# A change to a kernel

A Trainium2 kernel in raw Bass. Each change is traced through the code before it is run; then its result is given, and at the end why.

## The inputs

From the reference program:

~~~python
D_MODEL = 1024
BATCH = 1
SEQ = 256
DEPTH = 2
HG_HEADS = 4
HG_W = D_MODEL // 4
HG_DK = HG_W // HG_HEADS
ML_HEADS = 4
ML_W = D_MODEL // 4
ML_DH = ML_W // ML_HEADS
FX_HEADS = 8
FX_W = D_MODEL // 2
FX_DH = FX_W // FX_HEADS
D_MIX = HG_W + ML_W + FX_W
SPLIT_SIZES = (HG_W, HG_W, HG_W, HG_W, ML_W, ML_W, ML_W, ML_HEADS, ML_HEADS, ML_W, FX_W, FX_W, FX_W, FX_HEADS)
D_IN = 4 * HG_W + 4 * ML_W + 2 * ML_HEADS + 3 * FX_W + FX_HEADS
CONV_K = 4
CHUNK = 64
Q_BLOCK = 128
D_FF = ((8 * D_MODEL // 3 + 127) // 128) * 128
N_EXPERTS = 8
TOP_K = 2
D_FF_EXPERT = 7 * D_MODEL // 2
EXPERT_BLOCK = 256
N_DENSE = (DEPTH + 1) // 2
N_MOE = DEPTH // 2
EPS = 1e-6
kernel_name = "hymba_style_hgrn2_mlstm_fox_moe"
_drawn_inputs = setup_inputs
def setup_inputs(seed: int = 0) -> dict:
    key = jax.random.key(seed)
    ks = jax.random.split(key, 24)
    f32 = jnp.float32
    def nrm(k, shape, scale):
        return jax.random.normal(k, shape, f32) * scale
    return {
        "x": nrm(ks[0], (BATCH, SEQ, D_MODEL), 1.0),
        "attn_norm": 1.0 + nrm(ks[1], (DEPTH, D_MODEL), 0.02),
        "w_in": nrm(ks[2], (DEPTH, D_MODEL, D_IN), D_MODEL ** -0.5),
        "hgrn_lb": nrm(ks[3], (DEPTH, HG_W), 0.5),
        "hgrn_norm": 1.0 + nrm(ks[4], (DEPTH, HG_W), 0.02),
        "mlstm_conv": nrm(ks[5], (DEPTH, CONV_K, 2 * ML_W), CONV_K ** -0.5),
        "mlstm_b_i": nrm(ks[6], (DEPTH, ML_HEADS), 0.1),
        "mlstm_b_f": jnp.linspace(3.0, 6.0, ML_HEADS, dtype=f32)[None, :] + nrm(ks[7], (DEPTH, ML_HEADS), 0.1),
        "mlstm_norm": 1.0 + nrm(ks[8], (DEPTH, ML_W), 0.02),
        "fox_b_f": jnp.linspace(1.0, 6.0, FX_HEADS, dtype=f32)[None, :] + nrm(ks[9], (DEPTH, FX_HEADS), 0.1),
        "w_out": nrm(ks[10], (DEPTH, D_MIX, D_MODEL), D_MIX ** -0.5),
        "ffn_norm": 1.0 + nrm(ks[11], (DEPTH, D_MODEL), 0.02),
        "dense_w_gate": nrm(ks[12], (N_DENSE, D_MODEL, D_FF), D_MODEL ** -0.5),
        "dense_w_up": nrm(ks[13], (N_DENSE, D_MODEL, D_FF), D_MODEL ** -0.5),
        "dense_w_down": nrm(ks[14], (N_DENSE, D_FF, D_MODEL), D_FF ** -0.5),
        "router": nrm(ks[15], (N_MOE, D_MODEL, N_EXPERTS), D_MODEL ** -0.5),
        "moe_w_gate": nrm(ks[16], (N_MOE, N_EXPERTS, D_MODEL, D_FF_EXPERT), D_MODEL ** -0.5),
        "moe_w_up": nrm(ks[17], (N_MOE, N_EXPERTS, D_MODEL, D_FF_EXPERT), D_MODEL ** -0.5),
        "moe_w_down": nrm(ks[18], (N_MOE, N_EXPERTS, D_FF_EXPERT, D_MODEL), D_FF_EXPERT ** -0.5),
        "final_norm": 1.0 + nrm(ks[19], (D_MODEL,), 0.02),
    }
def setup_inputs(seed=0):
    import zlib
    import numpy as np
    out = dict(_drawn_inputs(seed))
    spreads = {}
    factors = {'hgrn_norm': 7.991,
     'mlstm_b_i': 64.0,
     'mlstm_norm': 4.786,
     'final_norm': 22.561,
     'ffn_norm': 2.864}
    for name, (base, spread) in spreads.items():
        noise = np.random.default_rng([zlib.crc32(name.encode()), seed]).standard_normal(out[name].shape)
        drawn = base * np.exp(spread * noise) if base else spread * noise
        out[name] = __import__('jax').numpy.asarray(drawn.astype(out[name].dtype))
    for name, factor in factors.items():
        out[name] = (out[name] * factor).astype(out[name].dtype)
    return out
~~~

## The kernel

This version passes the check below. Parts that the changes do not touch are left out, as marked.

~~~python
from contextlib import ExitStack
import concourse.bass as bass
# ... lines 3 to 8 stand in the diff
AX = mybir.AxisListType
EPS = 1e-6
BIG = 1e30
BANK = 512
def kernel_body(nc, x, attn_norm, w_in, hgrn_lb, hgrn_norm, mlstm_conv, mlstm_b_i,
# ... lines 14 to 16 left out
    _, SEQ, D = x.shape
    DEPTH = w_in.shape[0]
    T = SEQ // P
    KD = D // P
    HW = hgrn_norm.shape[1]
    FW = D - 2 * HW
    DH = 64
    NH = HW // DH
# ... lines 25 to 27 left out
    NE = router.shape[2]
# ... lines 29 to 38 left out
    SLABS = [[(HF0, HW), (HQ0, HW)], [(MQ0, 2 * HW)], [(FQ0, FW)], [(FK0, FW)], [(FV0, FW)],
             [(MV0, HW), (MO0, HW)], [(HI0, 2 * HW)]]
    FEATURE_MAJOR = [True, True, True, True, False, False, False]
    NHALF = 2 * len(SLABS)
    STEPS = NHALF - 2
# ... lines 44 to 60 stand in the diff
            return ctx.enter_context(nc.sbuf_tensor(name, shape, dt))
        def sem(name):
            return ctx.enter_context(nc.semaphore(name))
        ps = [ctx.enter_context(nc.psum_tensor(f"bank{i}", [P, BANK], F32)) for i in range(8)]
# ... lines 65 to 72 stand in the diff
        PT = last_slot[:, 3072:4096]
        OM = last_slot[:, 0:1024].rearrange("p (t h d) -> p t h d", t=T, h=2 * NH)
        SQ = last_slot[:, 1024:2048].rearrange("p (t h d) -> p t h d", t=T, h=2 * NH)
# ... lines 76 to 98 stand in the diff
        MM = sb("MM", [P, 2 * P])
        LM = sb("LM", [P, 8, P])
        SEL = sb("SEL", [NH, NH, P])
        mhalf = sb("mhalf", [P, 2 * NH])
        PR = sb("PR", [68, P])
        PC = sb("PC", [P, 68])
# ... lines 105 to 108 left out
        LB = sb("LB", [P, 5, 2])
# ... lines 110 to 120 left out
        PCa = PC[:, 0:16].rearrange("p (l c) -> p l c", l=DEPTH)
        PCf = PC[:, 16:32].rearrange("p (l c) -> p l c", l=DEPTH)
        PCc = PC[:, 32:64].rearrange("p (l j c) -> p l j c", l=DEPTH, j=CK)
# ... lines 124 to 149 stand in the diff
        s_prT = sem("param_rows_turned")
        s_pc = sem("param_cols_ready")
        s_lb = sem("lower_bound_steps")
# ... lines 153 to 157 left out
        s_xt = sem("normalised_turned")
        s_hT = sem("hT_ready")
        s_res = sem("residual_added")
# ... lines 161 to 189 left out
        s_S = sem("attn_scores")
# ... lines 191 to 223 left out
        s_rt = sem("routing_steps")
        s_rx = sem("routing_exp")
        s_rk = sem("routing_ranks")
# ... lines 227 to 243 stand in the diff
        s_gi = sem("mlstm_g_turned")
        s_fr = sem("residual_final")
# ... lines 246 to 251 stand in the diff
        RT_DIFF = RT_CHOSEN + 1
        block = ctx.enter_context(nc.Block())
        @block.sync
        def _(sp):
            sp.dma_start(X[:, :, :], x[0].rearrange("(t p) d -> p t d", p=P)).then_inc(s_x, 16)
            sp.dma_start(PR[0:16, :], attn_norm.rearrange("l (c p) -> (l c) p", p=P)).then_inc(s_par, 16)
            sp.dma_start(PR[16:32, :], ffn_norm.rearrange("l (c p) -> (l c) p", p=P)).then_inc(s_par, 16)
            sp.dma_start(PR[32:64, :], mlstm_conv.rearrange("l j (c p) -> (l j c) p", p=P)).then_inc(s_par, 16)
            sp.dma_start(PR[64:68, :], hgrn_lb.rearrange("l (c p) -> (l c) p", p=P)).then_inc(s_par, 16)
            for l in range(DEPTH):
                for src, c0, n in ((mlstm_b_i, 0, NH), (mlstm_b_f, NH, NH), (fox_b_f, 2 * NH, NFH)):
                    sp.dma_start(GB[:, l, c0:c0 + n], src[l:l + 1, :].to_broadcast([P, n])).then_inc(s_par, 16)
                wi = w_in[l].rearrange("(k p) n -> p k n", p=P)
                sp.dma_start(WG[:, l, :, 0:2 * NH], wi[:, :, MI0:MI0 + 2 * NH]).then_inc(s_par, 16)
                sp.dma_start(WG[:, l, :, 2 * NH:16], wi[:, :, FF0:FF0 + NFH]).then_inc(s_par, 16)
            def slot(s, k, n):
                return ring[:, s * SLOT:s * SLOT + k * n].rearrange("p (k n) -> p k n", k=k)
            released = {}
            def claim(u):
                if u - RING in released:
                    sp.wait_ge(*released[u - RING])
                return u % RING
            def columns(u, w, pieces):
                s, at = claim(u), 0
# ... lines 276 to 281 left out
            def rows(u, w, r0, n):
                s = claim(u)
                sp.dma_start(slot(s, n // P, D), w[r0:r0 + n, :].rearrange("(j p) n -> p j n", p=P))\
                    .then_inc(w_loaded[s], LOADED)
            for l in range(DEPTH):
                u = unit_base[l]
                for i, pieces in enumerate(SLABS):
                    columns(u + i, w_in[l], pieces)
                    released[u + i] = (s_pp, NHALF * l + 2 * i + 2)
                    if l == 0 and i == 0:
                        for ll in range(DEPTH):
                            sp.dma_start(HNG[:, ll, 0:HW], hgrn_norm[ll:ll + 1, :].to_broadcast([P, HW])).then_inc(s_par, 16)
                            sp.dma_start(HNG[:, ll, HW:], mlstm_norm[ll:ll + 1, :].to_broadcast([P, HW])).then_inc(s_par, 16)
                        sp.dma_start(RW[:, :, :], router[0].rearrange("(k p) e -> p k e", p=P)).then_inc(s_par, 16)
# ... lines 296 to 300 left out
                if l == 0:
                    for c0, n in DCH:
                        columns(u, dense_w_gate[0], [(c0, n)])
                        columns(u + 1, dense_w_up[0], [(c0, n)])
                        rows(u + 2, dense_w_down[0], c0, n)
                        blocks = (c0 + n) // P
# ... lines 307 to 337 stand in the diff
            sp.wait_ge(s_lg, 1)
            sp.dma_start(fgain, final_norm.rearrange("(a d) -> a d", a=1).to_broadcast([P, D])).then_inc(s_fg, 16)
            for t in range(T):
                sp.wait_ge(s_fin, t + 1)
                sp.dma_start(out[0, t * P:(t + 1) * P, :], XN[:, t, :]).then_inc(s_out, 16)
            sp.wait_ge(s_out, 16 * T)
        @block.gpsimd
        def _(pool):
# ... lines 346 to 350 left out
            def select(ap, op, pattern, base, mult, fill):
                pool.wait_ge(s_cst, n[0])
                done(pool.affine_select(out=ap, in_=ap, compare_op=op, fill=fill, base=base,
                                        pattern=pattern, channel_multiplier=mult))
# ... lines 355 to 390 left out
            for l in range(DEPTH):
# ... lines 392 to 395 left out
                for k in range(1, LEVELS):
# ... lines 397 to 402 left out
                    pool.tensor_tensor(KDk[:, k % 2, :], HK[:, :], DX[:, k % 2, :], ALU.mult).then_inc(s_kd, 1)
                pool.wait_ge(s_gr, l + 1)
                pool.tensor_scalar(G2[:, :, NH:, :], G2[:, :, NH:, :], 0.5, 0.5, ALU.mult, ALU.add).then_inc(s_g2, 1)
                pool.wait_ge(s_g2, 2 * l + 1)
                g2 = G2[:, :, :, :].rearrange("p t h d -> p t (h d)")
                pool.tensor_tensor(g2, g2, HNG[:, l, :].unsqueeze(1).to_broadcast([P, T, 2 * HW]), ALU.mult).then_inc(s_g2, 1)
                for t in range(T):
                    pool.wait_ge(s_hs, T * l + t + 1)
                    pool.tensor_scalar(hs[:, 1, t, :], hs[:, 0, t, :], 1.0 / DH, EPS, ALU.mult, ALU.add).then_inc(s_hr0, 1)
# ... lines 412 to 417 stand in the diff
        def _(act):
            def square_sums(i):
                if i == 0:
                    act.wait_ge(s_x, 16)
# ... lines 422 to 429 stand in the diff
                b = ps[i % 2]
                two = b[:, :].rearrange("p (c t) -> p c t", c=2)
                t = i % 2
                if i == 0:
                    act.copy(FZ, b[:, :]).then_inc(s_pe, 1)
                elif i == 1:
                    act.copy(HQ[:, :], b[:, :]).then_inc(s_pe, 1)
                elif i in (2, 3):
                    act.wait_ge(s_pad, l + 1)
                    act.copy(MR[:, 2 * t:2 * t + 2, CK - 1:], two).then_inc(s_pe, 1)
                elif i in (4, 5):
                    act.mul(FQ[:, 2 * t:2 * t + 2, :], two, SCALE).then_inc(s_pe, 1)
                elif i in (6, 7):
                    act.copy(FK[:, 2 * t:2 * t + 2, :], two).then_inc(s_pe, 1)
                elif i in (8, 9):
                    act.copy(FV[:, t, :], b[:, :]).then_inc(s_pe, 1)
                elif i in (10, 11):
                    act.copy(VM[:, t, :, 0:DH], b[:, 0:HW].rearrange("p (h d) -> p h d", h=NH))
                    act.copy(G2[:, t, NH:, :], b[:, HW:].rearrange("p (h d) -> p h d", h=NH)).then_inc(s_pe, 1)
# ... lines 449 to 489 left out
            for l in range(DEPTH):
# ... lines 491 to 501 left out
                else:
                    for c in range(2):
                        ins = act.activation(HK[:, 256 * c:256 * c + 256], NK[:, 256 * c:256 * c + 256], ACT.Exp,
                                             scale=-1.0, bias=LB[:, 3, c:c + 1])
# ... lines 506 to 531 left out
                act.activation(G2[:, :, NH:, :], G2[:, :, NH:, :], ACT.Tanh, scale=0.5).then_inc(s_gr, 1)
                act.wait_ge(s_ho, l + 1)
                act.copy(OM[:, :, 0:NH, :], ps[0][:, :].rearrange("p (t h d) -> p t h d", t=T, h=NH)).then_inc(s_oc, 1)
# ... lines 535 to 543 left out
                act.copy(mixT[:, 0:4, 0:P], ps[3][:, :].rearrange("p (c t) -> p c t", c=4)).then_inc(s_me, 1)
                square_sums(2 * l + 1)
                if l == 0:
                    for i in range(DFF // P):
                        act.wait_ge(s_gu, i + 1)
# ... lines 549 to 575 stand in the diff
        def _(dve):
            def bc(ap, shape):
                return ap.to_broadcast(shape)
            def normalise(i):
                dve.wait_ge(s_rms, i + 1)
                for t in range(T):
                    dve.tensor_scalar(XN[:, t, :], X[:, t, :], st[:, i, 1, t:t + 1], None, ALU.mult).then_inc(s_xn, 1)
            def turned(i, gain):
                for b in range(4):
                    t, c = b // 2, 4 * (b % 2)
                    dve.wait_ge(s_xt, 4 * i + b + 1)
                    dve.tensor_tensor(hT[:, c:c + 4, t * P:(t + 1) * P], ps[b][:, :].rearrange("p (c t) -> p c t", c=4),
                                      bc(gain[:, c:c + 4].unsqueeze(2), [P, 4, P]), ALU.mult).then_inc(s_hT, 1)
            def add_residual(ready):
                for n in range(2):
                    for t in range(T):
                        ready(n, t)
                        xs = X[:, t, n * BANK:(n + 1) * BANK]
                        dve.tensor_tensor(xs, xs, ps[4 + 2 * n + t][:, :], ALU.add).then_inc(s_res, 1)
# ... lines 595 to 667 left out
            for l in range(DEPTH):
# ... lines 669 to 747 left out
                for t in range(T):
# ... lines 749 to 754 left out
                    dve.tensor_tensor(OM[:, t, NH:, :], ps[1 + t][:, 0:NH * 65].rearrange("p (h e) -> p h e", h=NH)[:, :, 0:DH],
                                      bc(dn[:, 1, t, :].unsqueeze(2), [P, NH, DH]), ALU.mult).then_inc(s_oh, 1)
                for t in range(T):
                    dve.wait_ge(s_sq, T * l + t + 1)
                    dve.tensor_reduce(hs[:, 0, t, :], SQ[:, t, :, :], AX.X, ALU.add).then_inc(s_hs, 1)
                for t in range(T):
                    dve.wait_ge(s_hr, T * l + t + 1)
                    dve.wait_ge(s_oh, T * (l + 1))
                    dve.tensor_tensor(OM[:, t, :, :], OM[:, t, :, :], bc(hs[:, 1, t, :].unsqueeze(2), [P, 2 * NH, DH]),
                                      ALU.mult).then_inc(s_on, 1)
                    dve.wait_ge(s_on, T * l + t + 1)
                    dve.wait_ge(s_g2, 2 * l + 2)
                    dve.tensor_tensor(OM[:, t, :, :], OM[:, t, :, :], G2[:, t, :, :], ALU.mult).then_inc(s_og, 1)
                dve.wait_ge(s_mt, T * l + 2)
                dve.tensor_copy(mixT[:, 0:4, P:SEQ], ps[0][:, :].rearrange("p (c t) -> p c t", c=4)).then_inc(s_me1, 1)
                add_residual(lambda n, t: dve.wait_ge(s_wo, 4 * l + 2 * n + t + 1))
                normalise(2 * l + 1)
                turned(2 * l + 1, PCf[:, l, :])
                if l == 0:
                    for i in range(DFF // P):
                        dve.wait_ge(s_sg, i + 1)
                        if i >= 4:
# ... lines 777 to 782 stand in the diff
                step[0] += 1
                dve.wait_ge(s_rt, step[0])
            def row(r):
                return RT[:, r, :].rearrange("p (t e) -> p t e", t=T)
            def top(src, eq, cs, first, v):
# ... lines 788 to 827 left out
            def by_job(dst, src):
                then(dve.tensor_tensor(oh[1], oh[0], bc(src.unsqueeze(1), full), ALU.mult))
                then(dve.tensor_reduce(dst, oh[1], AX.X, ALU.add))
            by_job(JB[:, 2, :], cidx[:, 1, :])
            then(dve.tensor_copy(jobs[:, 0:16], JB[:, 2, :]))
            dve.tensor_copy(jobs[:, 16:17], JB[:, 1, 15:16]).then_inc(s_jl, 1)
# ... lines 834 to 864 stand in the diff
            for t in range(T):
                dve.wait_ge(s_xn, 2 * (2 * DEPTH) + t + 1)
                dve.tensor_tensor(XN[:, t, :], XN[:, t, :], fgain, ALU.mult).then_inc(s_fin, 1)
        @block.tensor
        def _(pe):
            def turn(i):
                for b in range(4):
                    t, c0 = b // 2, 4 * (b % 2)
# ... lines 873 to 875 left out
                    ins.then_inc(s_xt, 1)
            def wslot(s, k, n):
                return ring[:, s * SLOT:s * SLOT + k * n].rearrange("p (k n) -> p k n", k=k)
            def unit(u, k, n):
                pe.wait_ge(w_loaded[u % RING], LOADED * (u // RING + 1))
                return wslot(u % RING, k, n)
            def project(l, i):
# ... lines 883 to 887 left out
                if FEATURE_MAJOR[s]:
                    for f in range(2):
                        c0 = (2 * (i % 2) + f) * P
# ... lines 891 to 921 left out
            def attn_scores(l, g):
                if g == 0:
                    pe.wait_ge(s_e0, 8 * (l + 1))
                    pe.wait_ge(s_pe, NHALF * l + 8)
                    pe.wait_ge(s_ls, 2 * l + 2)
                else:
                    pe.wait_ge(s_ex, 3 * l + g)
                heads = range(NFH) if g == 0 else range(4 * (g - 1), 4 * g)
                w, qt = (P, 0) if g == 0 else (SEQ, 1)
                for h in heads:
                    p, c = h % 2, h // 2
                    r = slice(DH * p, DH * p + DH)
                    o = ps[4 + p][:, (c * w) % BANK:(c * w) % BANK + w]
                    nlf = GA[:, 2, :, 2 * NH + h:2 * NH + h + 1]
                    pe.matmul(o, FQ[r, c, qt * P:(qt + 1) * P], FK[r, c, 0:w], start=True, stop=False)
                    if g:
                        pe.matmul(o[:, P:], nlf[:, 1, :].to_broadcast([P, P]), UO[:, 0:P], start=False, stop=False,
                                  skip_group_check=True)
                    pe.matmul(o[:, w - P:], ident[:, :], NM[:, :], start=False, stop=False, skip_group_check=True)
                    ins = pe.matmul(o, nlf[:, 0, :].to_broadcast([P, P]), UO[:, 0:w], start=False, stop=True)
                ins.then_inc(s_S, 1)
# ... lines 943 to 970 left out
            for l in range(DEPTH):
# ... lines 972 to 983 left out
                pe.matmul(ps[7][:, 36:40], UO[:, 0:P], GA[:, 1, 1, NH:2 * NH], start=False, stop=True).then_inc(s_cb, 1)
                for k in range(STEPS):
# ... lines 986 to 991 left out
                    if k == 2:
# ... lines 993 to 996 left out
                        for h in range(NH):
                            ins = pe.matmul(ps[4 + h // 2][:, (h % 2) * SEQ:(h % 2 + 1) * SEQ], SEL[:, h, :], gT[:, :],
                                            start=True, stop=True)
                        ins.then_inc(s_gb, 1)
                    if k < LEVELS:
# ... lines 1002 to 1012 stand in the diff
                        pe.wait_ge(s_lc, LEVELS * (l + 1))
                        for h in range(NH):
                            c, p = h // 2, h % 2
                            r = slice(DH * p, DH * p + DH)
                            ins = pe.matmul(ps[2 + p][:, c * SEQ:(c + 1) * SEQ], MC[r, 2 + c, 0:P], MC[r, c, :],
# ... lines 1018 to 1066 left out
                if l == 0:
                    NB = DFF // P
                    ub = len(SLABS) + 2
                    def down(i):
# ... lines 1071 to 1091 left out
                    down(NB - 2)
                    down(NB - 1)
            for t in range(T):
                for k in range(KD):
# ... lines 1096 to 1101 stand in the diff
            pe.matmul(ps[7][:, 40:48], UO[:, P:], m[0], start=True, stop=False)
# ... lines 1103 to 1165 stand in the diff
def kernel(**inputs):
    import numpy as _np
    import concourse.bacc as _bacc
# ... lines 1169 to 1176 left out
    shape = _np.shape(inputs['x'])
# ... lines 1178 to 1181 left out
~~~

## The check

Each version is built for the chip and then run in the instruction-level simulator with its race detector on. The run must end, and the outputs must be finite and agree with the reference within bounds. A version can fail by a data race, a semaphore race, a deadlock, NaN or inf, wrong values, a read of memory that it has not written, or a refusal by the build. The simulator fills memory that was never written with NaN and refuses most reads of bytes that still belong to an earlier tile.

## Change 1, to the kernel above

~~~diff
--- before.py
+++ after.py
@@ -3,6 +3,7 @@
 from concourse import mybir
 P = 128
 F32 = mybir.dt.float32
+F32R = mybir.dt.float32r
 I32 = mybir.dt.int32
 ALU = mybir.AluOpType
 ACT = mybir.ActivationFunctionType
@@ -44,17 +45,27 @@
     LEVELS = 9
     SLOT = KD * BANK
     RING = 6
-    ERING = RING + 1
     DCH = [(c, min(BANK, DFF - c)) for c in range(0, DFF, BANK)]
     ECH = [(c, BANK) for c in range(0, FE, BANK)]
     LAYER_UNITS = [len(SLABS) + 2 + 3 * len(DCH), len(SLABS) + 2]
     unit_base = [0, LAYER_UNITS[0]]
     UNITS = sum(LAYER_UNITS)
-    JOB_UNITS = 3 * len(ECH)
-    assert UNITS % RING == 0 and JOB_UNITS % ERING == 0
+    NCH = len(ECH)
+    ORDER = []
+    for c in range(NCH):
+        ORDER += [("gate", c, 0), ("gate", c, 1), ("up", c, 0), ("up", c, 1)]
+        if c:
+            ORDER += [("down", c - 1, 0), ("down", c - 1, 1)]
+    ORDER += [("down", NCH - 1, 0), ("down", NCH - 1, 1)]
+    AT = {piece: q for q, piece in enumerate(ORDER)}
+    NPC = len(ORDER)
+    PIECE = SLOT // 2
+    RAW = 7
+    SPLIT = 3
+    assert UNITS % RING == 0 and NPC % RAW == 0 and NPC % SPLIT == 0
     LOADED = 32
-    PER_JOB = JOB_UNITS // ERING
-    uses_before = [UNITS // RING] * RING + [0]
+    SHARED = 42240
+    MAXJOBS = NE + 2 * SEQ // (P + 1)
     NCAND = 2 * NE
     with ExitStack() as ctx:
         def sb(name, shape, dt=F32):
@@ -65,8 +76,19 @@
         X = sb("X", [P, T, D])
         XN = sb("XN", [P, T, D])
         hT = sb("hT", [P, KD, SEQ])
-        ring = sb("ring", [P, ERING * SLOT])
-        last_slot = ring[:, RING * SLOT:ERING * SLOT]
+        shared = -(-nc.sbuf_base // 32) * 32
+        sb("arena", [P, SHARED])
+        taken = {"layers": 0, "experts": 0}
+        def phase(which, name, shape, dt=F32):
+            at = taken[which]
+            n = 1
+            for d in shape[1:]:
+                n *= d
+            taken[which] = at + (n + 7) // 8 * 8
+            assert taken[which] <= SHARED, (which, name)
+            return nc.alloc_sbuf_tensor_at(name, shape, dt, offset=shared + 4 * at)
+        ring = phase("layers", "ring", [P, RING * SLOT])
+        last_slot = phase("layers", "attention", [P, 4096])
         FQ = last_slot[:, 0:1024].rearrange("p (c t) -> p c t", c=4)
         FK = last_slot[:, 1024:2048].rearrange("p (c t) -> p c t", c=4)
         FV = last_slot[:, 2048:3072].rearrange("p (t n) -> p t n", t=T)
@@ -76,23 +98,23 @@
         XNf = XN[:, :, :].rearrange("p t d -> p (t d)")
         FZ, TMP, LS, NK = (XNf[:, i * 512:(i + 1) * 512] for i in range(4))
         PP = [XNf[:, g * 1024:(g + 1) * 1024] for g in range(2)]
-        HQ = sb("HQ", [P, 512])
-        HK = sb("HK", [P, 512])
-        LF = sb("LF", [P, 512])
-        B = sb("B", [P, 512])
-        DX = sb("DX", [P, 2, 512])
-        QD = sb("QD", [P, 2, 512])
-        KDk = sb("KDk", [P, 2, 512])
-        SC = sb("SC", [P, 2, 4, P])
-        SX = sb("SX", [P, 2, 2, P])
-        HV = sb("HV", [P, T, HW])
-        MC = sb("MC", [P, 4, SEQ])
-        ER = sb("ER", [P, NH * 384])
+        HQ = phase("layers", "HQ", [P, 512])
+        HK = phase("layers", "HK", [P, 512])
+        LF = phase("layers", "LF", [P, 512])
+        B = phase("layers", "B", [P, 512])
+        DX = phase("layers", "DX", [P, 2, 512])
+        QD = phase("layers", "QD", [P, 2, 512])
+        KDk = phase("layers", "KDk", [P, 2, 512])
+        SC = phase("layers", "SC", [P, 2, 4, P])
+        SX = phase("layers", "SX", [P, 2, 2, P])
+        HV = phase("layers", "HV", [P, T, HW])
+        MC = phase("layers", "MC", [P, 4, SEQ])
+        ER = phase("layers", "ER", [P, NH * 384])
         MR = ER[:, 0:4 * (SEQ + 3)].rearrange("p (c t) -> p c t", c=4)
         E = ER[:, :].rearrange("p (c q n) -> p c q n", c=2, q=2)
-        VM = sb("VM", [P, T, NH, DH + 1])
-        G2 = sb("G2", [P, T, 2 * NH, DH])
-        mixT = sb("mixT", [P, KD, SEQ])
+        VM = phase("layers", "VM", [P, T, NH, DH + 1])
+        G2 = phase("layers", "G2", [P, T, 2 * NH, DH])
+        mixT = phase("layers", "mixT", [P, KD, SEQ])
         ident = sb("ident", [P, P])
         UO = sb("UO", [P, 2 * P])
         NM = sb("NM", [P, P])
@@ -124,26 +146,38 @@
         PCl = PC[:, 64:68].rearrange("p (l c) -> p l c", l=DEPTH)
         SG = [XNf[:, i * 256:(i + 1) * 256] for i in range(4)]
         HT = [XNf[:, 1024 + i * 256:1280 + i * 256] for i in range(4)]
-        xeT = MC[:, :, :].rearrange("p a b -> p (a b)").rearrange("p (c s) -> p c s", c=KD)
-        hid = [HV[:, :, :].rearrange("p a b -> p (a b)"), HQ[:, :]]
-        hidT = [HK[:, :], LF[:, :]]
-        ye = mixT[:, 0:4, :].rearrange("p a b -> p (a b)")
-        sil = [DX[:, 0, :], DX[:, 1, :]]
-        selS = mixT[:, 4, :].rearrange("p (t s) -> p t s", t=T)
-        selG = mixT[:, 5, :].rearrange("p (t s) -> p t s", t=T)
-        selGT = mixT[:, 6, :]
+        raw = phase("experts", "raw", [P, RAW, PIECE])
+        high = phase("experts", "high", [P, SPLIT, PIECE], F32R)
+        low = phase("experts", "low", [P, SPLIT, PIECE], F32R)
+        XGh = phase("experts", "XGh", [P, T, D], F32R)
+        XGl = phase("experts", "XGl", [P, T, D], F32R)
+        egain = phase("experts", "egain", [P, D])
+        xeh = phase("experts", "xeh", [P, KD, P], F32R)
+        xel = phase("experts", "xel", [P, KD, P], F32R)
+        sil = phase("experts", "sil", [P, 2, BANK])
+        hid = phase("experts", "hid", [P, 2, BANK])
+        hdh = phase("experts", "hdh", [P, 2, BANK], F32R)
+        hdl = phase("experts", "hdl", [P, 2, BANK], F32R)
+        yeh = phase("experts", "yeh", [P, D], F32R)
+        yel = phase("experts", "yel", [P, D], F32R)
+        selS = phase("experts", "selS", [P, T, P])
+        selR = phase("experts", "selR", [P, T, P], F32R)
+        selT = phase("experts", "selT", [P, SEQ], F32R)
+        gcol = phase("experts", "gcol", [P, T])
+        gslot = phase("experts", "gslot", [P, 1])
         fgain = hT[:, 0:4, :].rearrange("p a b -> p (a b)")
         iota = sb("iota", [P, P])
         cidx = sb("cidx", [P, 2, 16])
-        RT = sb("RT", [P, 12, 16])
+        RT = phase("experts", "RT", [P, 12, 16])
         RV = sb("RV", [P, 8, T])
-        RC = sb("RC", [P, 4, T, 16])
-        OH = QD[:, 0, :].rearrange("p (i n) -> p i n", i=2)
+        RC = phase("experts", "RC", [P, 4, T, 16])
+        OH = phase("experts", "OH", [P, 2, 256])
         JB = sb("JB", [P, 5, 16])
         jobs = sb("jobs", [P, 32], I32)
         s_x = sem("x_loaded")
         s_par = sem("params_loaded")
-        w_loaded = [sem(f"slot{i}_loaded") for i in range(ERING)]
+        w_loaded = [sem(f"slot{i}_loaded") for i in range(RING)]
+        raw_loaded = [sem(f"raw{i}_loaded") for i in range(RAW)]
         s_fg = sem("final_gain_loaded")
         s_out = sem("out_stored")
         s_cst = sem("consts_ready")
@@ -227,17 +261,25 @@
         s_jl = sem("job_list")
         s_sel = sem("job_selection")
         s_gx = sem("job_gathered")
-        s_xe = sem("job_tokens")
-        s_sgT = sem("job_selection_turned")
-        s_sgc = sem("job_selection_copied")
-        s_eg = sem("expert_gate")
-        s_eu = sem("expert_up")
+        s_sT = sem("job_selection_turned")
+        s_sTc = sem("job_selection_copied")
+        s_eg0 = sem("expert_gain_loaded")
+        s_xg = sem("tokens_with_gain")
+        s_xgh = sem("tokens_high")
+        s_xgl = sem("tokens_low")
+        s_hi = sem("piece_high")
+        s_lo = sem("piece_low")
+        s_used = sem("piece_used")
+        s_xh = sem("job_tokens_high")
+        s_xl = sem("job_tokens_low")
         s_es = sem("expert_silu")
         s_eh = sem("expert_hidden")
         s_et = sem("expert_hidden_turned")
-        s_ec = sem("expert_hidden_copied")
-        s_ed = sem("expert_down")
-        s_ey = sem("expert_out_copied")
+        s_hh = sem("expert_hidden_high")
+        s_hl = sem("expert_hidden_low")
+        s_yz = sem("expert_out_cleared")
+        s_yh = sem("expert_out_high")
+        s_yl = sem("expert_out_low")
         s_cz = sem("expert_combined")
         s_ca = sem("expert_added")
         s_me1 = sem("mix_turned_copied_tile1")
@@ -246,6 +288,10 @@
         s_fin = sem("final_scaled")
         def halves(ap, k):
             return ap.rearrange("p (n m) -> p n m", m=2 ** k)
+        def nth_piece(j, q):
+            return NPC * j + q + 1
+        def nth_use(j, q):
+            return NPC * j + q + 1 + SPLIT
         consts = []
         NPAR = 16 * (4 + 5 * DEPTH + 2 * DEPTH + 1)
         RT_CHOSEN = 13
@@ -307,31 +353,29 @@
                         released[u] = released[u + 1] = (s_gu, blocks)
                         released[u + 2] = (s_dd, blocks)
                         u += 3
-            def job_released(i, j):
-                sp.wait_ge((s_eg, s_eu, s_ed)[i % 3], j * len(ECH) + i // 3 + 1)
             def job(j, e):
-                for i in range(JOB_UNITS):
-                    s = i % ERING
-                    c0, n = ECH[i // 3]
-                    if i >= ERING:
-                        job_released(i - ERING, j)
-                    elif not isinstance(j, int):
-                        job_released(i + JOB_UNITS - ERING, j - 1)
-                    elif s < RING:
-                        claim(UNITS + s)
+                for q, (kind, c, h) in enumerate(ORDER):
+                    c0, n = ECH[c]
+                    if q >= RAW or not isinstance(j, int):
+                        sp.wait_ge(s_lo, nth_piece(j, q - RAW))
                     else:
-                        sp.wait_ge(s_res, 12)
-                    if i % 3 < 2:
-                        w = (moe_w_gate, moe_w_up)[i % 3]
-                        src = w[0, bass.ds(e, 1), :, c0:c0 + n].rearrange("o (k p) n -> p (o k) n", p=P)
-                        dst = slot(s, KD, n)
+                        claim(UNITS + q // 2)
+                    if kind == "down":
+                        m = n // 2
+                        src = moe_w_down[0, bass.ds(e, 1), c0 + h * m:c0 + (h + 1) * m, :]
+                        k = m // P
                     else:
-                        src = moe_w_down[0, bass.ds(e, 1), c0:c0 + n, :].rearrange("o (j p) n -> p (o j) n", p=P)
-                        dst = slot(s, n // P, D)
-                    sp.dma_start(dst, src).then_inc(w_loaded[s], LOADED)
+                        m = D // 2
+                        w = moe_w_gate if kind == "gate" else moe_w_up
+                        src = w[0, bass.ds(e, 1), h * m:(h + 1) * m, c0:c0 + n]
+                        k = m // P
+                    sp.dma_start(raw[:, q % RAW, :].rearrange("p (k n) -> p k n", k=k),
+                                 src.rearrange("o (k p) n -> p (o k) n", p=P)).then_inc(raw_loaded[q % RAW], 16)
             job(0, 0)
+            sp.wait_ge(s_res, 12)
+            sp.dma_start(egain[:, :], ffn_norm[DEPTH - 1:DEPTH, :].to_broadcast([P, D])).then_inc(s_eg0, 16)
             sp.wait_ge(s_jl, 1)
-            njobs = sp.value_load(jobs[0:1, 16:17], min_val=2, max_val=NCAND)
+            njobs = sp.value_load(jobs[0:1, 16:17], min_val=2, max_val=MAXJOBS)
             with sp.Fori(1, njobs) as j:
                 e = sp.value_load(jobs[0:1, bass.ds(j, 1)], min_val=0, max_val=NE - 1)
                 job(j, e)
@@ -412,6 +456,10 @@
                     pool.wait_ge(s_hr0, T * l + t + 1)
                     pool.tensor_tensor(hs[:, 1, t, :], hs[:, 1, t, :], mhalf[:, :], ALU.pow).then_inc(s_hr, 1)
                 inv_rms(2 * l + 1)
+            pool.wait_ge(s_eg0, 16)
+            for t in range(T):
+                pool.wait_ge(s_xt, 4 * (2 * DEPTH - 1) + 2 * t + 2)
+                pool.tensor_tensor(XN[:, t, :], XN[:, t, :], egain[:, :], ALU.mult).then_inc(s_xg, 1)
             inv_rms(2 * DEPTH)
         NCONST = consts[0]
         @block.scalar
@@ -422,8 +470,6 @@
                 elif i < 2 * DEPTH:
                     act.wait_ge(s_res, 4 * i)
                 for t in range(T):
-                    if i == 2 * DEPTH:
-                        pass
                     act.activation(XN[:, t, :], X[:, t, :], ACT.Square, accum_out=st[:, i, 0, t:t + 1]).then_inc(s_ss, 1)
             def evacuate(l, i):
                 act.wait_ge(s_pp, NHALF * l + i + 1)
@@ -549,27 +595,50 @@
                         if i >= 4:
                             act.wait_ge(s_ht, i - 3)
                         act.activation(SG[i % 4], ps[i % 4][:, 0:SEQ], ACT.Silu).then_inc(s_sg, 1)
+            def tokens_high(j):
+                for b in range(2):
+                    act.wait_ge(s_gx, 2 * j + b + 1)
+                    act.copy(xeh[:, 4 * b:4 * b + 4, :], ps[2 + b][:, :].rearrange("p (c s) -> p c s", c=4)).then_inc(s_xh, 1)
+            def out_high(j):
+                act.wait_ge(s_sTc, j + 1)
+                for n in range(2):
+                    act.activation(yeh[:, n * BANK:(n + 1) * BANK], ps[4 + n][:, :], ACT.Copy,
+                                   scale=gslot[:, 0:1]).then_inc(s_yh, 1)
+            for t in range(T):
+                act.wait_ge(s_xg, t + 1)
+                act.copy(XGh[:, t, :], XN[:, t, :]).then_inc(s_xgh, 1)
             act.wait_ge(s_rt, RT_DIFF)
             act.activation(RV[:, 3, :], RV[:, 2, :], ACT.Exp).then_inc(s_rx, 1)
+            tokens_high(0)
             act.wait_ge(s_jl, 1)
-            njobs = act.value_load(jobs[0:1, 16:17], min_val=2, max_val=NCAND)
-            NCH = len(ECH)
+            njobs = act.value_load(jobs[0:1, 16:17], min_val=2, max_val=MAXJOBS)
             with act.Fori(0, njobs) as j:
-                act.wait_ge(s_sgT, j + 1)
-                act.copy(selGT, ps[4][:, 0:SEQ]).then_inc(s_sgc, 1)
-                for c in range(NCH):
-                    act.wait_ge(s_eg, j * NCH + c + 1)
-                    if c >= 2:
-                        act.wait_ge(s_eh, j * NCH + c - 1)
-                    act.activation(sil[c % 2], ps[2 * (c % 2)][:, :], ACT.Silu).then_inc(s_es, 1)
-                    if c >= 1:
-                        act.wait_ge(s_et, j * NCH + c)
-                        act.copy(hidT[(c - 1) % 2], ps[6][:, :]).then_inc(s_ec, 1)
-                act.wait_ge(s_et, j * NCH + NCH)
-                act.copy(hidT[(NCH - 1) % 2], ps[6][:, :]).then_inc(s_ec, 1)
-                for n in range(2):
-                    act.wait_ge(s_ed, j * NCH + NCH)
-                    act.copy(ye[:, n * BANK:(n + 1) * BANK], ps[4 + n][:, :]).then_inc(s_ey, 1)
+                for q in range(NPC):
+                    act.wait_ge(raw_loaded[q % RAW], 16 * (NPC // RAW) * j + 16 * (q // RAW + 1))
+                    act.wait_ge(s_used, nth_use(j, q - SPLIT))
+                    act.copy(high[:, q % SPLIT, :], raw[:, q % RAW, :]).then_inc(s_hi, 1)
+                    p = q - (SPLIT - 1)
+                    if q == SPLIT - 1:
+                        act.wait_ge(s_used, nth_use(j, -1))
+                        out_high(j)
+                    if q == 9:
+                        act.wait_ge(s_sT, j + 1)
+                        act.copy(gslot[:, :], ps[7][:, SEQ:SEQ + 1])
+                        act.copy(selT[:, :], ps[7][:, 0:SEQ]).then_inc(s_sTc, 1)
+                    if p >= 0 and ORDER[p][0] == "gate" and ORDER[p][2] == 1:
+                        c = ORDER[p][1]
+                        act.wait_ge(s_used, nth_use(j, p))
+                        if c >= 2:
+                            act.wait_ge(s_eh, NCH * j + c - 1)
+                        act.activation(sil[:, c % 2, :], ps[2 * (c % 2)][:, :], ACT.Silu).then_inc(s_es, 1)
+                        if c:
+                            act.wait_ge(s_et, NCH * j + c)
+                            act.copy(hdh[:, (c - 1) % 2, :], ps[6][:, :]).then_inc(s_hh, 1)
+                act.wait_ge(s_et, NCH * j + NCH)
+                act.copy(hdh[:, (NCH - 1) % 2, :], ps[6][:, :]).then_inc(s_hh, 1)
+                tokens_high(j + 1)
+            act.wait_ge(s_used, nth_use(njobs - 1, NPC - 1))
+            out_high(njobs)
             act.wait_ge(s_fr, 1)
             square_sums(2 * DEPTH)
         @block.vector
@@ -777,6 +846,9 @@
                             dve.wait_ge(s_dd, i - 3)
                         dve.tensor_tensor(HT[i % 4], SG[i % 4], ps[i % 4][:, SEQ:2 * SEQ], ALU.mult).then_inc(s_ht, 1)
                     add_residual(lambda n, t: dve.wait_ge(s_dd, DFF // P))
+            for t in range(T):
+                dve.wait_ge(s_xgh, t + 1)
+                dve.tensor_tensor(XGl[:, t, :], XN[:, t, :], XGh[:, t, :].bitcast(F32), ALU.subtract).then_inc(s_xgl, 1)
             step = [0]
             def then(ins):
                 ins.then_inc(s_rt, 1)
@@ -834,31 +906,68 @@
             for q in range(2):
                 for t in range(T):
                     by_job(RC[:, 2 + q, t, :], RC[:, q, t, :])
+            def select(j):
+                for t in range(T):
+                    slot_of = RC[:, 2, t, bass.ds(j, 1)]
+                    dve.tensor_scalar(selS[:, t, :], iota[:, :], slot_of, None, ALU.is_equal)
+                    dve.tensor_scalar(selR[:, t, :], iota[:, :], slot_of, None, ALU.is_equal)
+                    ins = dve.tensor_copy(gcol[:, t:t + 1], RC[:, 3, t, bass.ds(j, 1)])
+                ins.then_inc(s_sel, 1)
+            def tokens_low(j):
+                for b in range(2):
+                    dve.wait_ge(s_xh, 2 * j + b + 1)
+                    dve.tensor_tensor(xel[:, 4 * b:4 * b + 4, :], ps[2 + b][:, :].rearrange("p (c s) -> p c s", c=4),
+                                      xeh[:, 4 * b:4 * b + 4, :].bitcast(F32), ALU.subtract).then_inc(s_xl, 1)
+            def out_low(j):
+                for n in range(2):
+                    dve.wait_ge(s_yh, 2 * j + n + 1)
+                    v = slice(n * BANK, (n + 1) * BANK)
+                    dve.scalar_tensor_tensor(out=yel[:, v], in0=ps[4 + n][:, :], scalar=gslot[:, 0:1],
+                                             in1=yeh[:, v].bitcast(F32), op0=ALU.mult, op1=ALU.subtract).then_inc(s_yl, 1)
+            def add_results(j, i):
+                n, t = i // 2, i % 2
+                dve.wait_ge(s_cz, 4 * j + i + 1)
+                xs = X[:, t, n * BANK:(n + 1) * BANK]
+                dve.tensor_tensor(xs, xs, ps[7][:, :], ALU.add).then_inc(s_ca, 1)
+            def hidden_low(j, c):
+                dve.wait_ge(s_hh, NCH * j + c + 1)
+                dve.tensor_tensor(hdl[:, c % 2, :], ps[6][:, :], hdh[:, c % 2, :].bitcast(F32), ALU.subtract).then_inc(s_hl, 1)
+            dve.memset(gslot[:, :], 0.0)
+            dve.memset(selT[:, :].bitcast(F32), 0.0).then_inc(s_sTc, 1)
+            dve.wait_ge(s_rt, step[0])
+            select(0)
+            tokens_low(0)
             dve.wait_ge(s_jl, 1)
-            njobs = dve.value_load(jobs[0:1, 16:17], min_val=2, max_val=NCAND)
-            NCH = len(ECH)
+            njobs = dve.value_load(jobs[0:1, 16:17], min_val=2, max_val=MAXJOBS)
             with dve.Fori(0, njobs) as j:
-                for t in range(T):
-                    slot_of = RC[:, 2, t, bass.ds(j, 1)]
-                    gate_of = RC[:, 3, t, bass.ds(j, 1)]
-                    dve.tensor_scalar(selS[:, t, :], iota[:, :], slot_of, None, ALU.is_equal)
-                    ins = dve.tensor_scalar(selG[:, t, :], iota[:, :], slot_of, gate_of, ALU.is_equal, ALU.mult)
-                ins.then_inc(s_sel, 1)
-                for b in range(2):
-                    dve.wait_ge(s_gx, 2 * j + b + 1)
-                    dve.tensor_tensor(xeT[:, 4 * b:4 * b + 4, :], ps[6 + b][:, :].rearrange("p (c s) -> p c s", c=4),
-                                      bc(PCf[:, 1, 4 * b:4 * b + 4].unsqueeze(2), [P, 4, P]), ALU.mult).then_inc(s_xe, 1)
-                for c in range(NCH):
-                    dve.wait_ge(s_es, j * NCH + c + 1)
-                    dve.wait_ge(s_eu, j * NCH + c + 1)
-                    if c >= 2:
-                        dve.wait_ge(s_et, j * NCH + c - 1)
-                    dve.tensor_tensor(hid[c % 2], sil[c % 2], ps[2 * (c % 2) + 1][:, :], ALU.mult).then_inc(s_eh, 1)
-                for n in range(2):
-                    for t in range(T):
-                        dve.wait_ge(s_cz, 4 * j + 2 * n + t + 1)
-                        xs = X[:, t, n * BANK:(n + 1) * BANK]
-                        dve.tensor_tensor(xs, xs, ps[2 * n + t][:, :], ALU.add).then_inc(s_ca, 1)
+                for q in range(NPC):
+                    dve.wait_ge(s_hi, nth_piece(j, q))
+                    dve.tensor_tensor(low[:, q % SPLIT, :], raw[:, q % RAW, :], high[:, q % SPLIT, :].bitcast(F32),
+                                      ALU.subtract).then_inc(s_lo, 1)
+                    p = q - (SPLIT - 1)
+                    if q == SPLIT - 1:
+                        out_low(j)
+                    if 0 <= p - 1 < 4:
+                        add_results(j, p - 1)
+                    if q == 20:
+                        dve.wait_ge(s_sT, j + 1)
+                        select(j + 1)
+                    if p >= 0 and ORDER[p][2] == 1:
+                        kind, c, _ = ORDER[p]
+                        if kind == "gate" and c:
+                            hidden_low(j, c - 1)
+                        if kind == "up":
+                            dve.wait_ge(s_es, NCH * j + c + 1)
+                            dve.wait_ge(s_used, nth_use(j, p))
+                            if c >= 2:
+                                dve.wait_ge(s_et, NCH * j + c - 1)
+                            dve.tensor_tensor(hid[:, c % 2, :], sil[:, c % 2, :], ps[2 * (c % 2) + 1][:, :], ALU.mult)\
+                                .then_inc(s_eh, 1)
+                hidden_low(j, NCH - 1)
+                tokens_low(j + 1)
+            out_low(njobs)
+            for i in range(4):
+                add_results(njobs, i)
             dve.memset(RV[:, 7, :], 0.0).then_inc(s_fr, 1)
             normalise(2 * DEPTH)
             dve.wait_ge(s_fg, 16)
@@ -1002,11 +1111,9 @@
                         level(l, k)
                     if k >= 9:
                         attn_apply(l, k - 9)
-                    if 7 <= k < 10:
-                        attn_scores(l, k - 7) if k == 7 else None
                     if 8 <= k < 11:
                         attn_turn(l, k - 8)
-                    if 8 <= k < 10:
+                    if 7 <= k < 10:
                         attn_scores(l, k - 7)
                     if k == 10:
                         pe.wait_ge(s_mc, l + 1)
@@ -1096,6 +1203,8 @@
                     ins = pe.matmul(ps[7][:, t * NE:(t + 1) * NE], hT[:, k, t * P:(t + 1) * P], RW[:, k, :],
                                     start=(k == 0), stop=(k == KD - 1))
             ins.then_inc(s_lg, 1)
+            pe.wait_ge(s_res, 12)
+            pe.matmul(ps[7][:, 64:66], ident[:, :], UO[:, 0:2], start=True, stop=True).then_inc(s_used, SPLIT)
             pe.wait_ge(s_rt, RT_CHOSEN)
             m = [RT[:, 10, t * NE:(t + 1) * NE] for t in range(T)]
             pe.matmul(ps[7][:, 32:40], UO[:, 0:P], m[0], start=True, stop=True)
@@ -1103,63 +1212,84 @@
             pe.matmul(ps[7][:, 40:48], UO[:, 0:P], m[1], start=False, stop=True)
             pe.matmul(ps[7][:, 48:56], UO[:, P:], m[0], start=True, stop=False)
             pe.matmul(ps[7][:, 48:56], UO[:, P:], m[1], start=False, stop=True).then_inc(s_rk, 1)
-            pe.wait_ge(s_jl, 1)
-            njobs = pe.value_load(jobs[0:1, 16:17], min_val=2, max_val=NCAND)
-            NCH = len(ECH)
-            with pe.Fori(0, njobs) as j:
-                def expert_unit(i, k, n):
-                    s = i % ERING
-                    pe.wait_ge(w_loaded[s], j * (PER_JOB * LOADED) + LOADED * (uses_before[s] + i // ERING + 1))
-                    return wslot(s, k, n)
-                def turn_hidden(c):
-                    pe.wait_ge(s_eh, j * NCH + c + 1)
-                    if c:
-                        pe.wait_ge(s_ec, j * NCH + c)
-                    for b in range(4):
-                        ins = pe.transpose(ps[6][:, b * P:(b + 1) * P], hid[c % 2][:, b * P:(b + 1) * P], ident[:, :])
-                    ins.then_inc(s_et, 1)
-                def expert_down(c):
-                    w = expert_unit(3 * c + 2, 4, D)
-                    pe.wait_ge(s_ec, j * NCH + c + 1)
-                    for b in range(4):
-                        for n in range(2):
-                            ins = pe.matmul(ps[4 + n][:, :], hidT[c % 2][:, b * P:(b + 1) * P], w[:, b, n * BANK:(n + 1) * BANK],
-                                            start=(c == 0 and b == 0), stop=(c == NCH - 1 and b == 3))
-                    ins.then_inc(s_ed, 1)
+            def gather(j):
                 pe.wait_ge(s_sel, j + 1)
                 for b in range(2):
                     for c in range(4):
+                        v = slice((4 * b + c) * P, (4 * b + c + 1) * P)
+                        for i, (g, t) in enumerate(((XGh, 0), (XGh, 1), (XGl, 0), (XGl, 1))):
+                            ins = pe.matmul(ps[2 + b][:, c * P:(c + 1) * P], g[:, t, v], selR[:, t, :],
+                                            start=(i == 0), stop=(i == 3))
+                    ins.then_inc(s_gx, 1)
+            def combine(j, i):
+                n, t = i // 2, i % 2
+                if i == 0:
+                    pe.wait_ge(s_yl, 2 * j + 2)
+                    pe.wait_ge(s_sTc, j + 1)
+                else:
+                    pe.wait_ge(s_ca, 4 * j + i)
+                st_ = selT[:, t * P:(t + 1) * P]
+                pe.matmul(ps[7][:, :], st_, yeh[:, n * BANK:(n + 1) * BANK], start=True, stop=False)
+                pe.matmul(ps[7][:, :], st_, yel[:, n * BANK:(n + 1) * BANK], start=False, stop=True).then_inc(s_cz, 1)
+            pe.wait_ge(s_xgl, T)
+            gather(0)
+            pe.wait_ge(s_jl, 1)
+            njobs = pe.value_load(jobs[0:1, 16:17], min_val=2, max_val=MAXJOBS)
+            with pe.Fori(0, njobs) as j:
+                def three(o, xh, xl, wh, wl, first, last):
+                    pe.matmul(o, xh, wh, start=first, stop=False)
+                    pe.matmul(o, xh, wl, start=False, stop=False)
+                    return pe.matmul(o, xl, wh, start=False, stop=last)
+                def turn_hidden(c):
+                    pe.wait_ge(s_eh, NCH * j + c + 1)
+                    if c:
+                        pe.wait_ge(s_hl, NCH * j + c)
+                    for b in range(4):
+                        ins = pe.transpose(ps[6][:, b * P:(b + 1) * P], hid[:, c % 2, b * P:(b + 1) * P], ident[:, :])
+                    ins.then_inc(s_et, 1)
+                for q, (kind, c, h) in enumerate(ORDER):
+                    if q == AT["down", NCH - 1, 0]:
+                        turn_hidden(NCH - 1)
+                        gather(j + 1)
+                    if (kind, h) == ("gate", 0):
+                        if c == 0:
+                            pe.wait_ge(s_xl, 2 * j + 2)
+                        elif c >= 2:
+                            pe.wait_ge(s_eh, NCH * j + c - 1)
+                    if (kind, h) == ("down", 0):
+                        if c == 0:
+                            pe.wait_ge(s_yl, 2 * j + 2)
+                        pe.wait_ge(s_hl, NCH * j + c + 1)
+                    pe.wait_ge(s_lo, nth_piece(j, q))
+                    hi, lo = high[:, q % SPLIT, :], low[:, q % SPLIT, :]
+                    if kind == "down":
+                        for b in range(2):
+                            bb_ = 2 * h + b
+                            v = slice(bb_ * P, (bb_ + 1) * P)
+                            for n in range(2):
+                                w = slice(b * D + n * BANK, b * D + (n + 1) * BANK)
+                                ins = three(ps[4 + n][:, :], hdh[:, c % 2, v], hdl[:, c % 2, v], hi[:, w], lo[:, w],
+                                            c == 0 and bb_ == 0, c == NCH - 1 and bb_ == 3)
+                    else:
+                        o = ps[2 * (c % 2) + (kind == "up")][:, :]
+                        for k in range(4):
+                            w = slice(k * BANK, (k + 1) * BANK)
+                            ins = three(o, xeh[:, 4 * h + k, :], xel[:, 4 * h + k, :], hi[:, w], lo[:, w],
+                                        h == 0 and k == 0, h == 1 and k == 3)
+                    ins.then_inc(s_used, 1)
+                    if 1 <= q < 5:
+                        combine(j, q - 1)
+                    if q == 6:
+                        pe.wait_ge(s_ca, 4 * j + 4)
                         for t in range(T):
-                            ins = pe.matmul(ps[6 + b][:, c * P:(c + 1) * P], XN[:, t, (4 * b + c) * P:(4 * b + c + 1) * P],
-                                            selS[:, t, :], start=(t == 0), stop=(t == T - 1))
-                    ins.then_inc(s_gx, 1)
-                for t in range(T):
-                    ins = pe.transpose(ps[4][:, t * P:(t + 1) * P], selG[:, t, :], ident[:, :])
-                ins.then_inc(s_sgT, 1)
-                pe.wait_ge(s_xe, 2 * j + 2)
-                for c in range(NCH):
-                    for r in range(2):
-                        w = expert_unit(3 * c + r, KD, BANK)
-                        if r == 0 and c >= 2:
-                            pe.wait_ge(s_eh, j * NCH + c - 1)
-                        for k in range(KD):
-                            ins = pe.matmul(ps[2 * (c % 2) + r][:, :], xeT[:, k, :], w[:, k, :],
-                                            start=(k == 0), stop=(k == KD - 1))
-                        ins.then_inc((s_eg, s_eu)[r], 1)
-                        if c:
-                            if r == 0:
-                                turn_hidden(c - 1)
-                            else:
-                                if c == 1:
-                                    pe.wait_ge(s_sgc, j + 1)
-                                expert_down(c - 1)
-                turn_hidden(NCH - 1)
-                expert_down(NCH - 1)
-                for n in range(2):
-                    pe.wait_ge(s_ey, 2 * j + n + 1)
-                    for t in range(T):
-                        pe.matmul(ps[2 * n + t][:, :], selGT[:, t * P:(t + 1) * P], ye[:, n * BANK:(n + 1) * BANK],
-                                  start=True, stop=True).then_inc(s_cz, 1)
+                            pe.transpose(ps[7][:, t * P:(t + 1) * P], selS[:, t, :], ident[:, :])
+                        for t in range(T):
+                            ins = pe.matmul(ps[7][:, SEQ:SEQ + 1], selS[:, t, :], gcol[:, t:t + 1], start=(t == 0), stop=(t == T - 1))
+                        ins.then_inc(s_sT, 1)
+                    if (kind, h) == ("gate", 1) and c:
+                        turn_hidden(c - 1)
+            for i in range(4):
+                combine(njobs, i)
 _INS = ['x', 'attn_norm', 'w_in', 'hgrn_lb', 'hgrn_norm', 'mlstm_conv', 'mlstm_b_i', 'mlstm_b_f', 'mlstm_norm',
         'fox_b_f', 'w_out', 'ffn_norm', 'dense_w_gate', 'dense_w_up', 'dense_w_down', 'router', 'moe_w_gate',
         'moe_w_up', 'moe_w_down', 'final_norm']
~~~

### Trace

1. The diff, in order.
 - Header: adds `F32R`. The `ERING` constants give way to `ORDER`, `NPC`, `PIECE`, `RAW = 7`, `SPLIT = 3`, `SHARED = 42240`, `MAXJOBS`.
 - Allocation: one `arena`, in which `phase("layers", ...)` and `phase("experts", ...)` overlap. The ring shrinks to 6 slots.
 - Tensors: expert buffers `raw`, `high`, `low`, `XGh`, `XGl`, `egain`, `xeh` and others; `RT`, `RC`, `OH` move into the expert phase.
 - Semaphores: `raw_loaded`, `s_eg0`, `s_xg`, `s_xgh`, `s_xgl`, `s_hi`, `s_lo`, `s_used` and others.
 - Sync queue: `job` is rewritten over pieces, and a load of `egain` comes after `job(0, 0)`.
 - Pool: `XN` times `egain`. ACT: `XGh`, `high`, token, hidden and output copies. DVE: `XGl`, `low` and the remainders.
 - PE: `attn_scores` calls are regrouped, a bank 7 matmul primes `s_used`, and gather, three-term products and combine move to F32R.

2. Constants. DFF = 2816, so `DCH` has 6 chunks. `LAYER_UNITS` = [27, 9], so UNITS = 36, and 36 % 6 = 0. `ECH` has 7 chunks, NPC = 7 * 6 = 42, and 42 % 7 = 42 % 3 = 0. The asserts hold. MAXJOBS = 8 + 512 // 129 = 11, so `select(j + 1)` reaches column 11 of 16.

3. Does the arena hold both phases?
 - Layers: 24576 + 4096 + 4*512 + 3*1024 + 1024 + 512 + 512 + 1024 + 1536 + 520 + 1024 + 2048 = 41992 words.
 - Experts: raw 14336, high and low 12288, XGh and XGl 4096, egain 1024, xeh and xel 2048, sil and hid 2048, hdh and hdl 2048, yeh and yel 2048, selS, selR and selT 768, gcol and gslot 16, RT 192, RC 128, OH 512 = 41552.
 - Both are below 42240. The old separate buffers, with RT and RC, came to 28672 + 13320 + 320 = 42312 words, so the arena does not grow the total.

4. Do the first raw loads overwrite live ring slots? `raw` piece q covers words 2048q to 2048q + 2047, which is half of ring slot q // 2. For q = 0..6, `claim(UNITS + q // 2)` looks up units 30 to 33. These are layer 1 slabs 3 to 6, in slots 0 to 3, and each has a `released` entry on `s_pp`. Every overwritten half belongs to the unit waited for. Closed by `sp.wait_ge(*released[u - RING])`.

5. `egain` covers words 30720 to 31743, where `DX` lay. The line before its load is `sp.wait_ge(s_res, 12)`. Layer 0 gives 8 increments and layer 1's attention gives 4, so the load comes after layer 1's mixing result. The destination is dead by then.

6. The regrouped `attn_scores`: formerly k = 7 called group 0, and k = 8, 9 called groups 1, 2 after `attn_turn`. Now `if 7 <= k < 10` makes the same calls, and at k = 7 `attn_turn` does not run. The PE order is the same.

7. The `s_used` arithmetic. The primer adds 3. `nth_use(0, q - 3)` = q + 1, so q = 0, 1, 2 ask for 1, 2, 3 and pass. q = 3 asks for 4, which is the first product's own increment. A middle piece, q = 20, asks for 21, which is piece 17's use. q = 41 asks for 42, piece 38's use. The reuse of `high` and `low` is counted rightly.

8. The sync queue, with real numbers. `job(0, 0)` walks all 42 pieces.
 - q = 0..6 take the `claim` branch.
 - q = 7: `if q >= RAW or not isinstance(j, int): sp.wait_ge(s_lo, nth_piece(j, q - RAW))`, with nth_piece(0, 0) = 1. The queue stands until `s_lo` is 1.
 - The `egain` load and its `.then_inc(s_eg0, 16)` are written after `job(0, 0)`, so the sequencer issues them only after all 35 waits from q = 7 to q = 41.

9. Who first increments `s_lo`? The semaphore is new, and its only increment is inside DVE's `with dve.Fori(0, njobs) as j`, on the `low` subtraction. Does DVE get there without `egain`? Before routing, DVE meets the added `dve.wait_ge(s_xgh, t + 1)`, with value 1 at t = 0.

10. Who increments `s_xgh`? Only ACT's `act.copy(XGh[:, t, :], XN[:, t, :]).then_inc(s_xgh, 1)`, after `act.wait_ge(s_xg, t + 1)`. Who increments `s_xg`? Only Pool's `pool.tensor_tensor(XN[:, t, :], XN[:, t, :], egain[:, :], ALU.mult)`, after `pool.wait_ge(s_eg0, 16)`. Who increments `s_eg0`? Only the load of step 8.

11. The cycle: the sync queue at q = 7 needs `s_lo` ≥ 1 from DVE. DVE needs `s_xgh` ≥ 1 from ACT, ACT needs `s_xg` ≥ 1 from Pool, and Pool needs `s_eg0` ≥ 16 from a load queued behind q = 7. Could an initial value break it? Only `s_used` and `s_sTc` are primed; `s_lo` and `s_eg0` start at 0. Could another queue issue the load? It is written once, as `sp.dma_start(egain[:, :], ...)`. The Trainium skill's DMA page puts a semaphore wait on the issuing sequencer before dispatch, so a later load on that queue cannot pass it. The four queues stop on every schedule. The old `job` also waited inside its loop, but its gather took the gain from `PCf`, loaded long before, so the old wait closed no cycle.

12. The primer matmul writes `ps[7][:, 64:66]` after `s_lg`, while DVE's routing reads the logits of bank 7 on lines left out. Is that a bank conflict? No printed wait orders that read after the primer, and the skill's PSUM page counts any two engines on one bank and quadrant, whatever the columns. But DVE is stopped in the `XGl` loop, which comes before routing, so the read never starts. It stays a second, possible fault.

13. Operand legality. The products pair F32R with F32R: `xeh`/`xel` and `hdh`/`hdl` with `high`/`low`, `XGh`/`XGl` with `selR`, and `selT` with `yeh`/`yel`. Transposes use F32 `selS` and `hid` with `ident`. Each DVE instruction has at most one PSUM tensor input. Pool reads `XN` and `egain`, both in SBUF. The primer's increment of 3 and the memset of `selT` through a bitcast are left to the builder, and nothing printed shows a refusal.

14. The `XN` rescale waits for `s_xt` ≥ 12 + 2t + 2, which is 14 and 16. At those values the transposes reading tile t are complete, so it does not race.

15. Ranking. The cycle of step 11 is certain and is met before routing or any expert product runs. The bank 7 question lies behind it and cannot be reached, and a build refusal is only a residual risk. The forecast is a deadlock: the sync queue stops at piece 7 of the first job, with the `egain` load that everyone else needs queued behind it.

Verdict before the run: it deadlocks (chance of passing: 3 in 100).

### Result

The version deadlocked.

~~~text
DeadlockException: Deadlock detected!
simulate(): machine quiescent with 43 timeline(s) still parked — deadlock:
  core 0 I-1144: parked on SemWait { wait: SyncWait { sync_type: semaphore, id: 201, ant_name: Some("tokens_with_gain"), wait_mode: sem_ge_imm, wait_value: Some(1), wait_reg: None }, receive_overhead_ns: 8 }
  core 0 I-196: parked on SemWait { wait: SyncWait { sync_type: semaphore, id: 205, ant_name: Some("piece_low"), wait_mode: sem_ge_imm, wait_value: Some(1), wait_reg: None }, receive_overhead_ns: 0 }
  core 0 I-2011: parked on SemWait { wait: SyncWait { sync_type: semaphore, id: 202, ant_name: Some("tokens_high"), wait_mode: sem_ge_imm, wait_value: Some(1), wait_reg: None }, receive_overhead_ns: 7 }
[cut]
~~~

## Trying a fix

Step 11's cycle: "tokens_with_gain", "tokens_high" and "piece_low" each wait for 1, on ACT, DVE and the sync queue. The message is cut before any Pool line. The `egain` load must precede piece 7's wait; placing it there keeps the seven early piece loads ahead.

~~~diff
--- before.py
+++ after.py
@@ -357,4 +357,7 @@
                 for q, (kind, c, h) in enumerate(ORDER):
                     c0, n = ECH[c]
+                    if q == RAW and isinstance(j, int):
+                        sp.wait_ge(s_res, 12)
+                        sp.dma_start(egain[:, :], ffn_norm[DEPTH - 1:DEPTH, :].to_broadcast([P, D])).then_inc(s_eg0, 16)
                     if q >= RAW or not isinstance(j, int):
                         sp.wait_ge(s_lo, nth_piece(j, q - RAW))
@@ -373,6 +376,4 @@
                                  src.rearrange("o (k p) n -> p (o k) n", p=P)).then_inc(raw_loaded[q % RAW], 16)
             job(0, 0)
-            sp.wait_ge(s_res, 12)
-            sp.dma_start(egain[:, :], ffn_norm[DEPTH - 1:DEPTH, :].to_broadcast([P, D])).then_inc(s_eg0, 16)
             sp.wait_ge(s_jl, 1)
             njobs = sp.value_load(jobs[0:1, 16:17], min_val=2, max_val=MAXJOBS)
~~~

The load now follows pieces 0 to 6 and waits only for `s_res` 12, which needs no expert piece, so Pool, ACT and DVE can reach the product loop. It is still issued once, so `s_eg0` ends at 16, and no space changes. Code behind the old stop now runs for the first time: the bank 7 primer beside the routing reads, the F32R products and left-out writes to `RT` or `RC` are the remaining risks. A pass is more likely than not. Chance of passing: 77 in 100.

The patched version failed with a data race.

~~~text
PsumBankConflict: PSUM bank conflict (core 0): DVE READ(bank7) and the earlier PE WRITE(bank7) both use PSUM bank 7, partitions 0-31, and nothing orders them: the earlier instruction is PE instruction #1416 and engine DVE is only synchronized with PE instructions through #1415. Two engines may not access one 2048-byte PSUM bank within the same 32-partition quadrant at the same time, reads included and whether or not their bytes overlap (here partitions 0-127 on PE and 0-127 on DVE): the bank is one single-ported RAM per partition and the hardware does not arbitrate. On trn2 the NEFF runs to completion and NRT reports TRAINIUM_NC_ERROR_TYPE_PSUM_COLLISION (NRT_EXEC_COMPLETED_WITH_ERR, code 1004), a colliding read can return corrupted data and a colliding Activation or DVE write is mostly dropped; measured for every pairing of a PE write, an Activation read or write and a DVE read or write in one block, clean across quadrants and across banks. Order the two with a semaphore wait, or put them on different banks. (neuron-cc's scheduler fences such pairs, in a pass concourse does not run;
~~~

### A second try, on top of the first

The first try's fault is gone: the run passed the `XGl` loop, and a second fault that the deadlock hid now shows, the one step 12 left open. The message, cut at its end, names a DVE read and PE write #1416 of bank 7, with DVE synchronized only through #1415. Likely #1415 is the last router matmul, which increments `s_lg`, and #1416 the added primer on `ps[7][:, 64:66]`. The primer waits only for `s_res`, so it may run while DVE reads the logits; disjoint columns do not help. In bank 7, behind the last router matmul, it must start after those reads and end before DVE's next read. After `pe.wait_ge(s_rt, RT_CHOSEN)` both hold: the ranking matmuls already write bank 7 on that wait, and the last increments `s_rk` behind the primer. Another bank would need its own trace.

~~~diff
--- before.py
+++ after.py
@@ -1206,6 +1206,6 @@
             ins.then_inc(s_lg, 1)
             pe.wait_ge(s_res, 12)
+            pe.wait_ge(s_rt, RT_CHOSEN)
             pe.matmul(ps[7][:, 64:66], ident[:, :], UO[:, 0:2], start=True, stop=True).then_inc(s_used, SPLIT)
-            pe.wait_ge(s_rt, RT_CHOSEN)
             m = [RT[:, 10, t * NE:(t + 1) * NE] for t in range(T)]
             pe.matmul(ps[7][:, 32:40], UO[:, 0:P], m[0], start=True, stop=True)
~~~

The primer now shares the wait that already protects the ranking matmuls, and `s_rk` follows it in PE order, so both neighbouring DVE reads are ordered. No cycle arises: ACT first needs `s_used` in its job loop, after routing. The count stays 3. The printed waits of gather, combine, hidden and output copies order their banks. What remains is code still unrun: the F32R products, indices at `j + 1`, and left-out routing lines. Chance of passing: 80 in 100.

The patched version passed the check.

The pass confirms that with the `egain` load before piece 7's wait and the primer behind `s_rt` the program ends with outputs within bounds; the patched version was not run on a chip. The two patches cure both faults and keep the whole change. Given up is a primer ahead of routing, which no printed wait needs. Which instructions #1415 and #1416 are was a guess, as was the place of the logit reads in left-out lines. The last patch moves only the primer behind the wait, so the pass bears out that #1416 is the primer; the DVE reads themselves stay unprinted.

## Why change 1 failed

The first fault is decided by the code: one queue issues in program order. The Trainium skill's DMA page adds that a semaphore wait is held on the issuing sequencer before dispatch. A chip would therefore hang as well (not run). Before the change the expert gather took its gain from `PCf`, loaded long before.

The second fault falls under the rule of the skill's PSUM page: two engines may not use one bank in one 32-partition quadrant at once, reads included and whatever the columns. Before the change PE wrote nothing to bank 7 between the last router matmul and `pe.wait_ge(s_rt, RT_CHOSEN)`.

The trace in hindsight. Steps 8 to 11 decided the deadlock, from the position of the `egain` load to the closed cycle. The recounts agree: 41992 and 41552 words, 35 waits from q = 7 to q = 41, and uses 4, 21 and 42.

Step 12's conflict in bank 7, left there as possible, is real: the run after the first try reached it. Step 13's builder doubts are settled: the failing version was built and ran, and the patched version keeps the increment of `SPLIT` and the memset of `selT`.

To carry over. When a load is added to a queue after a loop that holds waits for buffer reuse, trace whether the engine that frees those buffers needs that load first. If it does, the load must be issued before the first wait that depends on it, or from a queue that is not part of the cycle. A possible fault behind a deadlock still has to be settled, and mended if it is real, since removing the deadlock lets that code run.
